# A change to a kernel

A Trainium2 kernel in Tile. Each change is traced through the code before it is run; then its result is given, and at the end why.

## The inputs

From the reference program:

~~~python
D_MODEL = 1024
BATCH = 1
SEQ = 1024
DEPTH = 2
GRID_W = 64
CTX_LEN = 256
D_MIX = D_MODEL
HEAD_DIM = 64
POOL_GROUPS = 4
POOL_WINDOWS = (2, 4, 8, 16)
POOL_DIM = D_MIX // 4
POOL_GROUP_DIM = POOL_DIM // POOL_GROUPS
NA_HEADS = (D_MIX - POOL_DIM) // 2 // HEAD_DIM
NA_DIM = NA_HEADS * HEAD_DIM
NA_KH = 8
NA_KW = 16
RET_HEADS = (D_MIX - POOL_DIM - NA_DIM) // HEAD_DIM
RET_DIM = RET_HEADS * HEAD_DIM
RET_CHUNK = 128
D_FF = 2816
CONV_W = 3
ROPE_BASE = 10000.0
ROT_QUARTER = HEAD_DIM // 4
EPS = 1e-6
NEG_INF = -1e30
IN_SIZES = (POOL_DIM, NA_DIM, NA_DIM, NA_DIM, RET_DIM, RET_DIM, RET_DIM, RET_DIM)
IN_DIM = sum(IN_SIZES)
SPLIT_POINTS = tuple(int(s) for s in np.cumsum(IN_SIZES)[:-1])
kernel_name = "hybrid_pool_na_retention_dit"
_drawn_inputs = setup_inputs
def setup_inputs(seed: int = 0) -> dict:
    key = jax.random.key(seed)
    ks = jax.random.split(key, 24)
    f32 = jnp.float32
    nrm = lambda k, shape, s: jax.random.normal(k, shape, f32) * s
    exps_f = 5.0 + jnp.arange(RET_HEADS, dtype=f32)[None, :] + 0.25 * jax.random.uniform(ks[11], (DEPTH, RET_HEADS), f32)
    exps_b = 5.0 + jnp.arange(RET_HEADS, dtype=f32)[None, :] + 0.25 * jax.random.uniform(ks[12], (DEPTH, RET_HEADS), f32)
    return {
        "x": nrm(ks[0], (BATCH, SEQ, D_MODEL), 1.0),
        "c": nrm(ks[1], (BATCH, D_MODEL), 1.0),
        "ctx": nrm(ks[2], (BATCH, CTX_LEN, D_MODEL), 1.0),
        "c_ctx": nrm(ks[3], (D_MODEL,), 1.0),
        "w_mod": nrm(ks[4], (DEPTH, D_MODEL, 6 * D_MODEL), 0.5 * D_MODEL ** -0.5),
        "b_mod": nrm(ks[5], (DEPTH, 6 * D_MODEL), 0.02),
        "norm1_g": 1.0 + nrm(ks[6], (DEPTH, D_MODEL), 0.02),
        "w_in": nrm(ks[7], (DEPTH, D_MODEL, IN_DIM), D_MODEL ** -0.5),
        "pool_w": nrm(ks[8], (DEPTH, POOL_GROUPS, POOL_GROUP_DIM, POOL_GROUP_DIM), POOL_GROUP_DIM ** -0.5),
        "pool_scale": 1.0 + nrm(ks[9], (DEPTH, POOL_DIM), 0.1),
        "na_rpb": nrm(ks[10], (DEPTH, NA_HEADS, 2 * NA_KH - 1, 2 * NA_KW - 1), 0.1),
        "ret_decay_fwd": jnp.log1p(-jnp.exp2(-exps_f)),
        "ret_decay_bwd": jnp.log1p(-jnp.exp2(-exps_b)),
        "ret_gn_g": 1.0 + nrm(ks[13], (DEPTH, RET_DIM), 0.02),
        "w_out": nrm(ks[14], (DEPTH, D_MIX, D_MODEL), D_MIX ** -0.5),
        "norm2_g": 1.0 + nrm(ks[15], (DEPTH, D_MODEL), 0.02),
        "w_up": nrm(ks[16], (DEPTH, D_MODEL, 2 * D_FF), D_MODEL ** -0.5),
        "conv_w": nrm(ks[17], (DEPTH, CONV_W, 2 * D_FF), CONV_W ** -0.5),
        "conv_b": nrm(ks[18], (DEPTH, 2 * D_FF), 0.02),
        "w_down": nrm(ks[19], (DEPTH, D_FF, D_MODEL), D_FF ** -0.5),
        "final_g": 1.0 + nrm(ks[20], (D_MODEL,), 0.02),
    }
def setup_inputs(seed=0):
    import zlib
    import numpy as np
    out = dict(_drawn_inputs(seed))
    spreads = {}
    factors = {'norm1_g': 7.067,
     'pool_scale': 2.9,
     'na_rpb': 22.856,
     'ret_gn_g': 8.0,
     'norm2_g': 6.207,
     'conv_b': 6.985,
     'final_g': 8.755}
    for name, (base, spread) in spreads.items():
        noise = np.random.default_rng([zlib.crc32(name.encode()), seed]).standard_normal(out[name].shape)
        drawn = base * np.exp(spread * noise) if base else spread * noise
        out[name] = __import__('jax').numpy.asarray(drawn.astype(out[name].dtype))
    for name, factor in factors.items():
        out[name] = (out[name] * factor).astype(out[name].dtype)
    return out
~~~

## The kernel

This version passes the check below. Parts that the changes do not touch are left out, as marked.

~~~python
from contextlib import ExitStack
import concourse.bass as bass
import concourse.tile as tile
from concourse import mybir
from concourse._compat import with_exitstack
F32 = mybir.dt.float32
F32R = mybir.dt.float32r
AF = mybir.ActivationFunctionType
ALU = mybir.AluOpType
AX = mybir.AxisListType
PSUM = bass.MemoryType.PSUM
DRAM = bass.MemoryType.DRAM
D = 1024
T = 1024
C = 256
N = T + C
KT = 8
DEPTH = 2
HEADS = 6
# ... lines 20 to 23 left out
PARTS = ((0, 512), (512, 512), (1024, 256))
# ... lines 25 to 27 left out
CP_N1, CP_N2, CP_BM, CP_PS, CP_GN, CP_CW, CP_CB, CP_END = 0, 8, 16, 64, 66, 69, 201, 245
@with_exitstack
def tile_trunk(ctx, tc, xT, ctxT, cc, w_mod, colp, w_in, pool_bd, rpbU, lgp, w_out, w_up, w_down, fing,
               ident_in, dmat, rope, poolc, out):
    nc = tc.nc
    cst = ctx.enter_context(tc.tile_pool(name="cst", bufs=1))
    xp = ctx.enter_context(tc.tile_pool(name="xp", bufs=8))
    wp = ctx.enter_context(tc.tile_pool(name="wp", bufs=2))
    dram = ctx.enter_context(tc.tile_pool(name="dram", bufs=1, space=DRAM))
    ident = cst.tile([128, 128], F32, name="ident")
    ones = cst.tile([128, 128], F32, name="ones")
# ... lines 39 to 45 stand in the diff
    r_dram = dram.tile([8, 128, N], F32, name="r_dram")
# ... lines 47 to 60 stand in the diff
            for cd in conds:
                acc = mod[l][cd][:, i:i + 1]
                bm = cp[l][:, CP_BM + i:CP_BM + i + 1]
                if cd == conds[-1]:
                    nc.vector.tensor_tensor_reduce(wm, wm, sc[:, cd], 1.0, bm, ALU.mult, ALU.add, acc)
                    continue
                for j in range(2):
                    sl = slice(512 * j, 512 * j + 512)
                    nc.vector.tensor_tensor_reduce(junk, wm[:, sl], sc[:, cd, sl], 1.0, acc if j else bm, ALU.mult, ALU.add, acc)
    def affine(l, which, cd):
# ... lines 71 to 84 stand in the diff
            ffn += [w_up[l, 2 * f], w_up[l, 2 * f + 1]]
            if f % 2 == 0 and f:
                ffn += [w_down[l, f - 2], w_down[l, f - 1]]
        plan += [(v, 2 + (i % 3 == 2)) for i, v in enumerate(ffn + [w_down[l, NF - 2], w_down[l, NF - 1]])]
    xpool = [None]
    def weights():
        while len(made) < len(plan):
            src, kind = plan[len(made)]
            if kind == 3 and xpool[0] is None or len(made) >= used[0] + (3 if kind > 1 else 2):
                break
            made.append(load_weights(src, xpool[0] if kind == 3 else wp, kind == 1))
        used[0] += 1
        return made[used[0] - 1]
    def load_weights(src, pool, qk):
        raw = wp.tile([128, KT, 128], F32, tag="raw", name="wraw")
        nc.sync.dma_start(raw.rearrange("p a b -> p (a b)"), src)
        nb = 2 if pool is wp else 1
        wh = pool.tile([128, KT, 128], F32R, tag="wh", name="wh", bufs=nb)
        wl = pool.tile([128, KT, 128], F32R, tag="wl", name="wl", bufs=nb)
        if qk:
            nc.scalar.mul(wh[:, :, 0:64], raw[:, :, 0:64], 0.125)
# ... lines 106 to 108 left out
        else:
            flat = "p a b -> p (a b)"
# ... lines 111 to 114 left out
        wh, wl = w
# ... lines 116 to 127 left out
        nc.vector.tensor_tensor(xl, src, xh.bitcast(F32), op=ALU.subtract)
        return xh, xl
    class Sums:
# ... lines 131 to 136 left out
        def add(self, h):
            if self.first:
                nc.scalar.activation(self.acc, h, AF.Square)
                self.first = False
                return
            sq = self.pool.tile([128, self.n], F32, tag="nt", name="sq", bufs=3)
            nc.scalar.activation(sq, h, AF.Square)
            nc.gpsimd.tensor_tensor(self.acc, self.acc, sq, op=ALU.add)
        def rstd(self, psp, ta, tb):
            m = self.n // 128
            ps = psp.tile([128, 4], F32, tag=ta, name="nps")
# ... lines 148 to 153 left out
            pb = psp.tile([128, 512], F32, tag=tb, name="npb")
# ... lines 155 to 158 left out
    def modulated(l, which, part, hs, pb, pool):
# ... lines 160 to 163 left out
        res = []
        for k in range(KT):
# ... lines 166 to 169 left out
            nc.vector.scalar_tensor_tensor(xl, t, B[:, k:k + 1], xh.bitcast(F32), op0=ALU.add, op1=ALU.subtract)
            res.append((xh, xl))
        return res
    def mixing(l, X, mp):
        nparts = 3
        last = l == DEPTH - 1
        yt = {}
        psp = mp.enter_context(tc.tile_pool(name=f"psm{l}", bufs=2, space=PSUM, reuse_waits="tile"))
        yparts = (0, 1) if last else (0, 1, 2)
        def feed(body, parts=(0, 1, 2)):
            w = weights()
            for part in parts:
                o, n = PARTS[part]
                ps = psp.tile([128, 512], F32, tag="g", name="gps", bufs=2)
                gemm(ps, w, X, part)
                body(ps[:, :n], part, o, n)
        def nbr():
            st = ExitStack()
            qk = st.enter_context(tc.tile_pool(name=f"qk{l}", bufs=2, reuse_waits="tile"))
# ... lines 189 to 194 stand in the diff
                    nc.gpsimd.memset(P[r][i], 0.0)
                    nc.gpsimd.memset(comb[r][i].rearrange("p a b c -> p (a b c)"), NEG)
            def v_body(store):
                vt = store["vt"]
                def body(ps, part, o, n):
                    if part < 2:
                        dst = vt[:, 0:T].rearrange("p (g r c) -> p r g c", r=16, c=8)[:, 8 * part:8 * part + 8]
                        nc.scalar.copy(dst, ps.rearrange("p (r g c) -> p r g c", r=8, c=8))
                    else:
                        nc.scalar.copy(vt[:, T:N], ps)
                return body
            def v_finish(store):
                vt = store["vt"]
                V = [ap.tile([128, 10, 128], F32R, tag="V", name="V", bufs=3) for _ in range(2)]
                for b0 in (8, 0, 4):
                    m = min(4, 10 - b0)
                    pt = psp.tile([128, 4, 2, 64], F32, tag="t", name="vps", bufs=2)
                    for j in range(m):
                        nc.tensor.transpose(pt[:, j], vt[:, (b0 + j) * 128:(b0 + j + 1) * 128], ident)
                    for hh in range(2):
                        hi = V[hh][:, b0:b0 + m, 0:64]
# ... lines 216 to 220 left out
            def qk_body(tl):
                qs, kh, kl = tl
                def body(ps, part, o, n):
                    if part < 2:
                        qv = [qs[i:i + 64, 0:T].rearrange("p (n r c) -> p r n c", r=16, c=16)[:, 8 * part:8 * part + 8] for i in (0, 64)]
                        khv, klv = [[t[i:i + 64, 0:T].rearrange("p (g r c) -> p r g c", r=16, c=8)[:, 8 * part:8 * part + 8]
                                     for i in (0, 64)] for t in (kh, kl)]
                        sq = ps[0:64].rearrange("p (r n c) -> p r n c", r=8, c=16)
                        sk = ps[64:128].rearrange("p (r g c) -> p r g c", r=8, c=8)
                    else:
                        qv = [qs[i:i + 64, T:N] for i in (0, 64)]
                        khv, klv = [[t[i:i + 64, T:N] for i in (0, 64)] for t in (kh, kl)]
                        sq, sk = ps[0:64], ps[64:128]
                    nc.scalar.copy(qv[0], sq)
                    nc.scalar.copy(khv[1], sk)
                    nc.scalar.copy(khv[0], sk)
                    nc.vector.tensor_tensor(qv[1], sq, qv[0].bitcast(F32), op=ALU.subtract)
                    nc.vector.tensor_tensor(klv[1], sk, khv[1].bitcast(F32), op=ALU.subtract)
                    nc.vector.tensor_tensor(klv[0], sk, khv[1].bitcast(F32), op=ALU.subtract)
# ... lines 240 to 252 left out
            def attend(h, tl, V, y):
                qs, kh, kl = tl
                hh = h % 2
                blocks = [0, 1, 2, 3] + ([] if last else [4])
                for n in blocks:
# ... lines 258 to 265 left out
                    pc = psp.tile([128, 2, 256], F32, tag="sc", name="pc", bufs=1)
# ... lines 267 to 298 left out
                    for t0 in range(0, nt, 2):
                        m = min(2, nt - t0)
                        pt = psp.tile([128, 2, 2, 128], F32, tag="t", name="pt", bufs=2)
# ... lines 302 to 306 left out
                        src = pt.rearrange("p j r q -> p j (r q)")[:, :m]
# ... lines 308 to 314 left out
                    rows = slice(hh * 64, hh * 64 + 64)
                    oth = slice(64 - hh * 64, 128 - hh * 64)
                    if loc:
                        dst = y[rows, 0:T].rearrange("p (r n c) -> p r n c", n=4, c=16)[:, :, n]
                        pov = po.rearrange("p (r c) -> p r c", c=16)
                    else:
                        dst = y[rows, T:N]
                        pov = po
                    nc.scalar.copy(dst, pov[oth])
                    nc.vector.tensor_tensor(dst, pov[rows], dst, op=ALU.add)
            rest = [list(range(16 + 6 * j, min(48, 22 + 6 * j))) for j in range(6)]
            def filler(j):
                i = fillers[j]
                t = ap.tile([128, N], F32, tag="vt", name="ft", bufs=1)
                ps_parts = yparts if i >= 21 else (0, 1, 2)
                def body(ps, part, o, n):
                    nc.scalar.mul(t[:, o:o + n], ps, 0.125 if 12 <= i < 15 else 1.0)
                feed(body, ps_parts)
                w = T if ps_parts == (0, 1) else N
                nc.sync.dma_start(r_dram[j, :, :w], t[:, :w])
            y = V = None
            for h in range(HEADS):
                if h % 2 == 0:
                    store = {"vt": ap.tile([128, N], F32, tag="vt", name="vt", bufs=1)}
                    feed(v_body(store))
                    V = v_finish(store)
                tl = qk_tiles()
                feed(qk_body(tl))
                load_comb(h)
# ... lines 344 to 350 stand in the diff
                if h % 2 == 0:
                    y = ap.tile([128, N], F32, tag="y", name="y", bufs=1)
                attend(h, tl, V, y)
                if h % 2 == 1:
                    w = N if not last else T
                    nc.sync.dma_start(y_dram[h // 2, :, :w], y[:, :w])
            for j in (5, 6, 7):
                filler(j)
            st.close()
        def ret():
            st = ExitStack()
            yp = mp.enter_context(tc.tile_pool(name=f"yp{l}", bufs=1, reuse_waits="tile"))
# ... lines 363 to 439 stand in the diff
                nc.gpsimd.tensor_tensor(dst[:, 0:T], t[:, 0:T], rope_sb[:, 0], op=ALU.mult)
                nc.vector.tensor_tensor(u, u, rope_sb[:, 1], op=ALU.mult)
# ... lines 442 to 453 stand in the diff
                    for j in range(m):
# ... lines 455 to 558 stand in the diff
        return yt, psp
    def layer(l, X, hsrc):
        last = l == DEPTH - 1
        parts = (0, 1) if last else (0, 1, 2)
        mp = ExitStack()
        yt, psp = mixing(l, X, mp)
        nap = mp.enter_context(tc.tile_pool(name=f"nap{l}", bufs=1, reuse_waits="tile"))
        for p in range(5):
            y = nap.tile([128, N], F32, name=f"yna{p}")
            w = T if last else N
            nc.sync.dma_start(y[:, :w], y_dram[p, :, :w])
            yt[(2, 3, 4, 0, 1)[p]] = y
        Y = [[split(yt[k][:, PARTS[part][0]:PARTS[part][0] + PARTS[part][1]], part) for part in parts] for k in range(KT)]
        fp = ExitStack()
        hp = fp.enter_context(tc.tile_pool(name=f"hp{l}", bufs=1, side="right", reuse_waits="tile"))
        mp.close()
        npl = fp.enter_context(tc.tile_pool(name=f"np{l}", bufs=2, reuse_waits="tile"))
        psf = fp.enter_context(tc.tile_pool(name=f"psf{l}", bufs=2, space=PSUM, reuse_waits="tile"))
        h = [hp.tile([128, T if last else N], F32, name=f"h{k}") for k in range(KT)]
        def hv(k, part):
            o, n = PARTS[part]
# ... lines 580 to 586 left out
        def wo(o, part, w):
            ps = psf.tile([128, 512], F32, tag="d", name="ops")
# ... lines 589 to 598 left out
        for part in parts:
# ... lines 600 to 603 left out
        for part in parts:
            pb = sums[part].rstd(psf, "d", "n")
            res = modulated(l, 1, part, [hv(k, part) for k in range(KT)], pb, npl)
# ... lines 607 to 628 left out
        def gated(a, b):
            nc.scalar.activation(a, a, AF.Silu)
            nc.vector.tensor_tensor(a, a, b, op=ALU.mult)
            n = T if last else N
            gh = npl.tile([128, n], F32R, tag="gh", name="gh", bufs=2)
            gl = npl.tile([128, n], F32R, tag="gl", name="gl", bufs=2)
            nc.scalar.copy(gh, a)
            nc.vector.tensor_tensor(gl, a, gh.bitcast(F32), op=ALU.subtract)
            return gh, gl
        def down1(g, w, part, o, add):
            o0, pn = PARTS[part]
            cd = 1 if part == 2 else 0
            ps = psf.tile([128, 512], F32, tag="d", name="dps")
            for i in range(2):
                c0 = i * 512 + (o % 4) * 128
                wh, wl = [t.rearrange("p a b -> p (a b)")[:, c0:c0 + 128] for t in w]
                gh, gl = [t[:, o0:o0 + pn] for t in g[i]]
                nc.tensor.matmul(ps[:, :pn], wh, gh, start=i == 0, stop=False)
                nc.tensor.matmul(ps[:, :pn], wl, gh, start=False, stop=False)
                nc.tensor.matmul(ps[:, :pn], wh, gl, start=False, stop=i == 1)
# ... lines 649 to 655 stand in the diff
                for half in range(2):
                    w = weights()
                    for o in range(4 * half, 4 * half + 4):
                        for part in parts:
                            down1(g, w, part, o, False)
# ... lines 661 to 667 stand in the diff
            for o in range(KT):
                down1(g, ws[o // 4], part, o, True)
        xpool[0] = None
        if last:
            for part in parts:
                pb = sums[part].rstd(psf, "d", "n")
                o0, n = PARTS[part]
                for k in range(KT):
                    nc.vector.scalar_tensor_tensor(hv(k, part), hv(k, part), fg[:, k:k + 1], pb[:, :n], op0=ALU.mult, op1=ALU.mult)
# ... lines 677 to 683 left out
        for part in parts:
            pb = sums[part].rstd(psf, "d", "n")
            res = modulated(1, 0, part, [hv(k, part) for k in range(KT)], pb, npl)
            for k in range(KT):
                Xn[k][part] = res[k]
        for k in range(KT):
            nc.sync.dma_start(h_dram[:, k], h[k][:, 0:T])
        fp.close()
        return Xn
# ... lines 693 to 700 stand in the diff
            if o == 0:
                for k in range(KT):
                    for i in (8 + k, k):
                        wm = npl.tile([128, 1024], F32, tag="wm", name="wm", bufs=4)
                        pr = npl.tile([128, 1024], F32, tag="pr", name="pr", bufs=2)
                        nc.sync.dma_start(wm, w_mod[0, i])
                        nc.gpsimd.tensor_tensor(pr, wm, sc[:, 1], op=ALU.mult)
                        nc.scalar.activation(pr, pr, AF.Copy, accum_out=mod[0][1][:, i:i + 1])
                        nc.vector.tensor_tensor_reduce(wm, wm, sc[:, 0], 1.0, cp[0][:, CP_BM + i:CP_BM + i + 1], ALU.mult, ALU.add, mod[0][0][:, i:i + 1])
        for k in range(KT):
            nc.sync.dma_start(h[k][:, T:N], ctxT[k * 128:(k + 1) * 128])
        affine(0, 0, 0)
        nc.vector.tensor_tensor(mod[0][1][:, 0:16], mod[0][1][:, 0:16], cp[0][:, CP_BM:CP_BM + 16], op=ALU.add)
        affine(0, 0, 1)
        for part in range(3):
            o, n = PARTS[part]
            s = Sums(part, npl, acc[:, o:o + n])
            for k in range(KT):
                s.add(h[k][:, o:o + n])
            pb = s.rstd(ps0, "a", "b")
            res = modulated(0, 0, part, [h[k][:, o:o + n] for k in range(KT)], pb, npl)
            for k in range(KT):
                X[k][part] = res[k]
    def src0(k, dst):
        nc.sync.dma_start(dst[:, 0:T], xT[k * 128:(k + 1) * 128])
        nc.sync.dma_start(dst[:, T:N], ctxT[k * 128:(k + 1) * 128])
    def src1(k, dst):
        nc.sync.dma_start(dst, h_dram[:, k])
    X = layer(0, X, src0)
    layer(1, X, src1)
_INS = ["xT", "ctxT", "cc", "w_mod", "colp", "w_in", "pool_bd", "rpbU", "lgp", "w_out", "w_up", "w_down", "fing",
        "ident", "dmat", "rope", "poolc"]
# ... lines 733 to 747 stand in the diff
    for p in range(128):
        d = p % 64
        t = (pos // 64 if d < 32 else pos % 64).astype(np.float32)
        ang = (t * inv[d % 16]).astype(np.float32).astype(np.float64)
        rope[0, p] = np.cos(ang)
        rope[1, p] = np.sin(ang) * (-1.0 if d % 32 < 16 else 1.0)
    poolc = np.zeros((128, 2, 17), np.float32)
# ... lines 755 to 762 left out
    return {"ident": np.eye(128, dtype=np.float32), "dmat": dm, "rope": rope, "poolc": poolc}
def _layout(np, a):
    o = {}
    col = lambda v: np.swapaxes(v.reshape(v.shape[:-1] + (-1, 128)), -1, -2)
# ... lines 767 to 776 left out
    wi = a["w_in"]
    cols = [wi[..., 1024:1408]]
    for h in range(HEADS):
        cols += [wi[..., 256 + 64 * h:320 + 64 * h], wi[..., 640 + 64 * h:704 + 64 * h]]
    cols += [wi[..., 1408:1792], wi[..., 1792:2176], wi[..., 2176:2560], wi[..., 2560:2944], wi[..., 0:256]]
    o["w_in"] = tiles(np.concatenate(cols, axis=-1))
    bd = np.zeros((DEPTH, 2, 128, 128), np.float32)
# ... lines 784 to 786 left out
    o["pool_bd"] = bd
    u = np.full((DEPTH, HEADS, 16, 15, 80), NEG, np.float32)
# ... lines 789 to 791 left out
    o["rpbU"] = u.reshape(DEPTH, HEADS, 16, 15, 10, 8).transpose(0, 1, 2, 4, 3, 5)
    f, b = a["ret_decay_fwd"], a["ret_decay_bwd"]
    lg = np.zeros((DEPTH, 128, 24), np.float32)
    lg[:, :, 0:6] = f[:, None]
# ... lines 796 to 806 stand in the diff
    o["w_up"] = tiles(up)
    dn = a["w_down"].reshape(DEPTH, NF // 2, 2, 128, 2, 512).transpose(0, 1, 4, 3, 2, 5)
    o["w_down"] = dn.reshape(DEPTH, NF, 128, D)
    o["fing"] = col(a["final_g"])
    o.update(_constants(np))
    return o
def kernel(**inputs):
# ... lines 814 to 821 left out
    for name in _INS:
        a = _np.ascontiguousarray(laid[name])
        arrays[f"in_{name}_dram"] = a
        args.append(nc.dram_tensor(f"in_{name}_dram", a.shape, _mybir.dt.from_np(a.dtype), kind="ExternalInput").ap())
    args.append(nc.dram_tensor("out_0_dram", (D, T), F32, kind="ExternalOutput").ap())
# ... lines 827 to 830 left out
~~~

## The check

Each version is built for the chip and then run in the instruction-level simulator with its race detector on. The run must end, and the outputs must be finite and agree with the reference within bounds. A version can fail by a data race, a semaphore race, a deadlock, NaN or inf, wrong values, a read of memory that it has not written, or a refusal by the build. The simulator fills memory that was never written with NaN and refuses most reads of bytes that still belong to an earlier tile. Tile gives a tile its slot at its first write; tiles of one tag take their slots in the order in which the code first writes them, while other ready work may be reordered; a deadlock over slots is found when the kernel is built.

## Change 1, to the kernel above

~~~diff
--- before.py
+++ after.py
@@ -39,7 +39,6 @@
     nhalf = cst.tile([128, 4], F32, name="nhalf")
     cp = [cst.tile([128, CP_END], F32, name=f"cp{l}") for l in range(DEPTH)]
     fg = cst.tile([128, KT], F32, name="fg")
-    sc = cst.tile([128, 2, D], F32, name="sc")
     mod = [[cst.tile([128, 48], F32, name=f"mod{l}{i}") for i in range(2)] for l in range(DEPTH)]
     aff = [[cst.tile([128, 16], F32, name=f"aff{l}{i}") for i in range(2)] for l in range(DEPTH)]
     y_dram = dram.tile([5, 128, N], F32, name="y_dram")
@@ -47,14 +46,17 @@
     h_dram = dram.tile([128, KT, T], F32, name="h_dram")
     nc.vector.memset(ones, 1.0)
     nc.vector.memset(nhalf, -0.5)
-    nc.sync.dma_start(sc, bass.AP(cc.tensor, cc.offset, [[0, 128], [1, 2 * D]]))
     nc.sync.dma_start(ident, ident_in)
     for l in range(DEPTH):
         nc.sync.dma_start(cp[l], colp[l])
     nc.sync.dma_start(fg, fing)
-    nc.scalar.activation(sc, sc, AF.Silu)
+    sc_dram = dram.tile([1, 2 * D], F32, name="sc_dram")
+    def load_sc(pool):
+        t = pool.tile([128, 2, D], F32, tag="sc", name="sc", bufs=1)
+        nc.sync.dma_start(t, bass.AP(sc_dram.tensor, sc_dram.offset, [[0, 128], [1, 2 * D]]))
+        return t
     junk = cst.tile([128, 512], mybir.dt.bfloat16, name="junk")
-    def mods(l, idx, conds):
+    def mods(l, idx, conds, sc):
         for i in idx:
             wm = wp.tile([128, 1024], F32, tag="raw", name="wm")
             nc.sync.dma_start(wm, w_mod[l, i])
@@ -71,14 +73,14 @@
         g = cp[l][:, CP_N1 if which == 0 else CP_N2:][:, :KT]
         s = mod[l][cd][:, 24 * which + 8:24 * which + 16]
         nc.vector.scalar_tensor_tensor(aff[l][cd][:, 8 * which:8 * which + 8], s, 1.0, g, op0=ALU.add, op1=ALU.mult)
-    fillers = (12, 15, 13, 16, 14, 17, 21, 22)
+    fillers = (21, 22, 12, 15, 13, 16, 14, 17)
     plan, made, used = [], [], [0]
     for l in range(DEPTH):
         for h in range(HEADS):
             plan += ([(w_in[l, h // 2], 0)] if h % 2 == 0 else []) + [(w_in[l, 3 + h], 1)]
             if h > 0:
                 plan.append((w_in[l, fillers[h - 1]], 0))
-        plan += [(w_in[l, i], 0) for i in fillers[5:] + (9, 10, 11, 18, 19, 20)]
+        plan += [(w_in[l, i], 0) for i in fillers[5:] + (9, 10, 18, 11, 19, 20)]
         plan += [(w_out[l, o], 0) for o in range(KT)]
         ffn = []
         for f in range(NF):
@@ -189,6 +191,7 @@
             ap = st.enter_context(tc.tile_pool(name=f"ap{l}", bufs=2, reuse_waits="tile"))
             fx = st.enter_context(tc.tile_pool(name=f"fx{l}", bufs=1, reuse_waits="tile"))
             P = [[fx.tile([128, 768], F32, name=f"P{r}{i}") for i in range(2)] for r in range(2)]
+            sc = load_sc(fx) if l == 0 else None
             comb = [[fx.tile([128, 10, 12, 8], F32, name=f"cb{r}{i}") for i in range(2)] for r in range(2)]
             for r in range(2):
                 for i in range(2):
@@ -344,7 +347,7 @@
                 if h > 0:
                     filler(h - 1)
                 if l == 0:
-                    mods(0, rest[h], (0, 1))
+                    mods(0, rest[h], (0, 1), sc)
                     if h == 5:
                         for cd in range(2):
                             affine(0, 1, cd)
@@ -363,77 +366,73 @@
             rp = st.enter_context(tc.tile_pool(name=f"rp{l}", bufs=1, reuse_waits="tile"))
             nch = 8 if last else 10
             chs = list(range(8)) + ([] if last else [8, 9])
-            pbd = rp.tile([128, 2, 128], F32, tag="at", name="pbd", bufs=2)
-            nc.sync.dma_start(pbd, pool_bd[l].rearrange("t p d -> p t d"))
+            rope_sb = rp.tile([128, 2, T], F32, name="rope_sb")
+            nc.sync.dma_start(rope_sb, rope.rearrange("a p t -> p a t"))
             pcs = rp.tile([128, 2, 17], F32, name="pcs")
             nc.sync.dma_start(pcs, poolc)
+            lg = rp.tile([128, 24], F32, name="lg")
+            nc.sync.dma_start(lg, lgp[l])
             PADX = 8
             W = T + C + 4 * PADX
-            def pool_tile(i):
-                pb = rp.tile([128, W], F32, tag="kr", name="pb")
-                sa = rp.tile([128, W], F32, tag="rw", name="sa", bufs=2)
-                sb = rp.tile([128, W], F32, tag="qr", name="sb")
-                offs = {0: PADX, 1: PADX + 512, 2: T + 3 * PADX}
-                nc.vector.memset(pb[:, 0:PADX], 0.0)
-                nc.vector.memset(pb[:, PADX + T:T + 3 * PADX], 0.0)
-                nc.vector.memset(pb[:, W - PADX:W], 0.0)
-                if last:
-                    nc.vector.memset(pb[:, T + 3 * PADX:W - PADX], 0.0)
-                nc.sync.dma_start(pb[:, PADX:PADX + T], r_dram[6 + i, :, 0:T])
+            offs = {0: PADX, 1: PADX + 512, 2: T + 3 * PADX}
+            low, high = slice(0, 64), slice(64, 128)
+            def pool_mean(i):
+                pb = rp.tile([128, W], F32, tag="rw", name="pb", bufs=2)
+                sa = rp.tile([128, W], F32, tag="kr", name="sa", bufs=2)
+                sb = rp.tile([128, W], F32, tag="kr", name="sb", bufs=2)
+                nc.gpsimd.memset(pb[:, 0:PADX], 0.0)
+                nc.gpsimd.memset(pb[:, PADX + T:T + 3 * PADX], 0.0)
+                nc.gpsimd.memset(pb[:, W - PADX:W] if not last else pb[:, T + 3 * PADX:W], 0.0)
+                nc.sync.dma_start(pb[:, PADX:PADX + T], r_dram[i, :, 0:T])
                 if not last:
-                    nc.sync.dma_start(pb[:, T + 3 * PADX:W - PADX], r_dram[6 + i, :, T:N])
-                g = nc.gpsimd
-                g.memset(sa, 0.0)
-                g.memset(sb, 0.0)
-                g.tensor_tensor(sa[:, 1:W], pb[:, 0:W - 1], pb[:, 1:W], op=ALU.add)
+                    nc.sync.dma_start(pb[:, T + 3 * PADX:W - PADX], r_dram[i, :, T:N])
+                add = lambda o, a, b: nc.vector.tensor_tensor(o, a, b, op=ALU.add)
                 if i == 0:
-                    g.tensor_tensor(sb[64:128, 1:W - 1], sa[64:128, 0:W - 2], sa[64:128, 2:W], op=ALU.add)
-                    g.tensor_copy(sb[0:64], sa[0:64])
-                    S = sb
+                    add(sa[:, 1:W], pb[:, 0:W - 1], pb[:, 1:W])
+                    add(sb[high, 2:W - 1], sa[high, 1:W - 2], sa[high, 3:W])
+                    srcs = ((low, sa), (high, sb))
                 else:
-                    g.tensor_tensor(sb[:, 1:W - 1], sa[:, 0:W - 2], sa[:, 2:W], op=ALU.add)
-                    g.tensor_tensor(sa[:, 2:W - 2], sb[:, 0:W - 4], sb[:, 4:W], op=ALU.add)
-                    g.tensor_tensor(sb[64:128, 4:W - 4], sa[64:128, 0:W - 8], sa[64:128, 8:W], op=ALU.add)
-                    g.tensor_copy(sb[0:64], sa[0:64])
-                    S = sb
-                for (a, n) in ((PADX, T), (T + 3 * PADX, C))[:1 if last else 2]:
-                    nc.vector.tensor_tensor(S[:, a:a + 8], S[:, a:a + 8], pcs[:, i, 0:8], op=ALU.mult)
-                    nc.vector.tensor_tensor(S[:, a + n - 8:a + n], S[:, a + n - 8:a + n], pcs[:, i, 8:16], op=ALU.mult)
-                nc.vector.scalar_tensor_tensor(S, S, pcs[:, i, 16:17], pb, op0=ALU.mult, op1=ALU.subtract)
-                y = rp.tile([128, N], F32, tag="vv", name="y")
+                    add(sa[:, 1:W], pb[:, 0:W - 1], pb[:, 1:W])
+                    add(sb[:, 2:W - 1], sa[:, 1:W - 2], sa[:, 3:W])
+                    add(sa[:, 4:W - 3], sb[:, 2:W - 5], sb[:, 6:W - 1])
+                    add(sb[high, 8:W - 7], sa[high, 4:W - 11], sa[high, 12:W - 3])
+                    srcs = ((low, sa), (high, sb))
+                for rows, S in srcs:
+                    for (a, n) in ((PADX, T), (T + 3 * PADX, C))[:1 if last else 2]:
+                        nc.vector.tensor_tensor(S[rows, a:a + 8], S[rows, a:a + 8], pcs[rows, i, 0:8], op=ALU.mult)
+                        nc.vector.tensor_tensor(S[rows, a + n - 8:a + n], S[rows, a + n - 8:a + n], pcs[rows, i, 8:16], op=ALU.mult)
+                        nc.vector.scalar_tensor_tensor(pb[rows, a:a + n], S[rows, a:a + n], pcs[rows, i, 16:17], pb[rows, a:a + n], op0=ALU.mult, op1=ALU.subtract)
+                return pb
+            def pool_out(i, pb):
+                pbd = rp.tile([128, 128], F32, tag="pbd", name="pbd", bufs=1)
+                nc.sync.dma_start(pbd, pool_bd[l, i])
+                y = rp.tile([128, N], F32, tag="vv", name="y", bufs=1)
                 for part in yparts:
                     o, n = PARTS[part]
                     ps = psp.tile([128, 512], F32, tag="o", name="pps", bufs=1)
-                    nc.tensor.matmul(ps[:, :n], pbd[:, i], S[:, offs[part]:offs[part] + n], start=True, stop=True)
+                    nc.tensor.matmul(ps[:, :n], pbd, pb[:, offs[part]:offs[part] + n], start=True, stop=True)
                     nc.scalar.mul(y[:, o:o + n], ps[:, :n], cp[l][:, CP_PS + i:CP_PS + i + 1])
                 w = T if last else N
                 nc.sync.dma_start(y_dram[3 + i, :, :w], y[:, :w])
-            pool_tile(0)
-            pool_tile(1)
-            dm = rp.tile([128, 770], F32, tag="kd", name="dm")
-            nc.sync.dma_start(dm, dmat)
-            lg = rp.tile([128, 24], F32, name="lg")
-            nc.sync.dma_start(lg, lgp[l])
             M = rp.tile([128, HEADS, 128], F32, name="M")
-            qtf = rp.tile([128, 3, 128], F32, name="qtf")
-            qtb = rp.tile([128, 3, 128], F32, name="qtb")
             kdec = rp.tile([128, 2, HEADS], F32, name="kdec")
-            cdec = rp.tile([128, HEADS], F32, name="cdec")
-            for h in range(HEADS):
-                e = rp.tile([128, 128], F32, tag="d2", name="e", bufs=1)
-                nc.scalar.activation(M[:, h], dm[:, 0:128], AF.Exp, scale=lg[:, h:h + 1])
-                nc.scalar.activation(e, dm[:, 256:384], AF.Exp, scale=lg[:, 6 + h:7 + h])
-                nc.gpsimd.tensor_tensor(M[:, h], M[:, h], dm[:, 128:256], op=ALU.mult)
-                nc.gpsimd.tensor_tensor(e, e, dm[:, 384:512], op=ALU.mult)
-                nc.gpsimd.tensor_tensor(M[:, h], M[:, h], e, op=ALU.add)
-            for p in range(3):
-                nc.scalar.activation(qtf[:, p], dm[:, 512:640], AF.Exp, scale=lg[:, 12 + p:13 + p])
-                nc.scalar.activation(qtb[:, p], dm[:, 640:768], AF.Exp, scale=lg[:, 15 + p:16 + p])
-            for d in range(2):
-                nc.scalar.activation(kdec[:, d], lg[:, 6 * d:6 * d + 6], AF.Exp, scale=dm[:, 768 + d:769 + d])
-            nc.scalar.activation(cdec, lg[:, 18:24], AF.Exp, scale=128.0)
-            rope_sb = rp.tile([128, 2, T], F32, name="rope_sb")
-            nc.sync.dma_start(rope_sb, rope.rearrange("a p t -> p a t"))
+            qdec = rp.tile([128, 2, HEADS], F32, name="qdec")
+            cdec = rp.tile([128, 6], F32, name="cdec")
+            def tables():
+                dm = rp.tile([128, 516], F32, tag="ru", name="dm", bufs=1)
+                nc.sync.dma_start(dm, dmat)
+                for d in range(2):
+                    src = lg[:, 6 * d:6 * d + 6]
+                    nc.scalar.activation(kdec[:, d], src, AF.Exp, scale=dm[:, 512 + d:513 + d])
+                    nc.scalar.activation(qdec[:, d], src, AF.Exp, scale=dm[:, 514 + d:515 + d])
+                nc.scalar.activation(cdec, lg[:, 12:18], AF.Exp, scale=128.0)
+                for h in range(HEADS):
+                    e = rp.tile([128, 128], F32, tag="d2", name="e", bufs=1)
+                    nc.scalar.activation(M[:, h], dm[:, 0:128], AF.Exp, scale=lg[:, h:h + 1])
+                    nc.scalar.activation(e, dm[:, 256:384], AF.Exp, scale=lg[:, 6 + h:7 + h])
+                    nc.gpsimd.tensor_tensor(M[:, h], M[:, h], dm[:, 128:256], op=ALU.mult)
+                    nc.gpsimd.tensor_tensor(e, e, dm[:, 384:512], op=ALU.mult)
+                    nc.gpsimd.tensor_tensor(M[:, h], M[:, h], e, op=ALU.add)
             def rotary(dst, t, parts):
                 u = rp.tile([128, T], F32, tag="ru", name="ru", bufs=1)
                 nc.vector.stream_shuffle(u, t[:, 0:T], [(j + 16) % 32 for j in range(32)])
@@ -442,12 +441,23 @@
                 nc.gpsimd.tensor_tensor(dst[:, 0:T], dst[:, 0:T], u, op=ALU.add)
                 if 2 in parts:
                     nc.scalar.copy(dst[:, T:N], t[:, T:N])
-            def pair(p):
-                kr = rp.tile([128, N], F32, tag="kr", name="kr")
+            def keys(p):
+                kr = rp.tile([128, N], F32, tag="kr", name="kr", bufs=2)
                 t = rp.tile([128, N], F32, tag="rw", name="kw", bufs=2)
-                nc.sync.dma_start(t, r_dram[2 * p])
+                nc.sync.dma_start(t, r_dram[2 + 2 * p])
+                vr = rp.tile([128, N], F32, tag="rw", name="vw", bufs=2)
+                nc.sync.dma_start(vr, r_dram[3 + 2 * p])
                 rotary(kr, t, (0, 1, 2))
-                kd = rp.tile([128, 10, 2, 2, 64], F32, tag="kd", name="kd")
+                vv = rp.tile([128, 10, 128], F32, tag="vv", name="vv", bufs=1)
+                kd = rp.tile([128, 10, 2, 2, 64], F32, tag="kd", name="kd", bufs=1)
+                S = rp.tile([128, 10, 2, 64], F32, tag="S", name="S", bufs=1)
+                for b0 in (8, 0, 4):
+                    m = min(4, 10 - b0)
+                    pt = psp.tile([128, 4, 128], F32, tag="t", name="vps2", bufs=2)
+                    for j in range(m):
+                        nc.tensor.transpose(pt[:, j], vr[:, (b0 + j) * 128:(b0 + j + 1) * 128], ident)
+                    nc.scalar.copy(vv[:, b0:b0 + m], pt[:, :m])
+                pks = {}
                 for b0 in (8, 0, 4):
                     m = min(4, 10 - b0)
                     pt = psp.tile([128, 4, 2, 64], F32, tag="t", name="kps", bufs=2)
@@ -455,104 +465,110 @@
                         nc.tensor.transpose(pt[:, j], kr[:, (b0 + j) * 128:(b0 + j + 1) * 128], ident)
                     for hh in range(2):
                         for d in range(2):
-                            dd = d if hh == 0 else 1 - d
                             s = kdec[:, d, 2 * p + hh:2 * p + hh + 1]
                             if d == 0:
-                                nc.scalar.mul(kd[:, b0:b0 + m, hh, dd], pt[:, :m, hh], s)
+                                nc.scalar.mul(kd[:, b0:b0 + m, hh, d], pt[:, :m, hh], s)
                             else:
-                                nc.vector.tensor_scalar(kd[:, b0:b0 + m, hh, dd], pt[:, :m, hh], s, None, op0=ALU.mult)
-                vr = rp.tile([128, N], F32, tag="rw", name="vw", bufs=2)
-                nc.sync.dma_start(vr, r_dram[2 * p + 1])
-                vv = rp.tile([128, 10, 128], F32, tag="vv", name="vv")
-                for b0 in (8, 0, 4):
+                                nc.vector.tensor_scalar(kd[:, b0:b0 + m, hh, d], pt[:, :m, hh], s, None, op0=ALU.mult)
+                    pk = psp.tile([128, 4, 2, 64], F32, tag="sc" if b0 == 8 else "s", name="pk", bufs=1 if b0 == 8 else 2)
+                    for j in range(m):
+                        for hh in range(2):
+                            for d in range(2):
+                                nc.tensor.matmul(pk[hh * 64:hh * 64 + 64, j, d], kd[:, b0 + j, hh, d], vv[:, b0 + j, hh * 64:hh * 64 + 64], start=True, stop=True)
+                    for j in range(m):
+                        pks[b0 + j] = pk[:, j]
+                orders = ((8, 9, 0, 1, 2, 3, 4, 5, 6, 7), (9, 8, 7, 6, 5, 4, 3, 2, 1, 0))
+                for d in range(2):
+                    nc.vector.memset(S[:, orders[d][0], d], 0.0)
+                for i in range(9):
+                    for d in range(2):
+                        a, b = orders[d][i], orders[d][i + 1]
+                        nc.vector.scalar_tensor_tensor(S[:, b, d], S[:, a, d], cdec[:, 3 * d + p:3 * d + p + 1], pks[a][:, d], op0=ALU.mult, op1=ALU.add)
+                return kr, vv, S
+            def query():
+                t = rp.tile([128, N], F32, tag="rw", name="qw", bufs=2)
+                def body(ps, part, o, n):
+                    nc.scalar.copy(t[:, o:o + n], ps)
+                feed(body, yparts)
+                qr = rp.tile([128, N], F32, tag="qr", name="qr", bufs=1)
+                rotary(qr, t, yparts)
+                return qr
+            def gate():
+                sg = rp.tile([128, N], F32, tag="sg", name="sg", bufs=2)
+                def body(ps, part, o, n):
+                    nc.scalar.activation(sg[:, o:o + n], ps, AF.Silu)
+                feed(body, yparts)
+                return sg
+            def mix(p, kr, vv, S, qr):
+                res = []
+                for b0 in (0, 4) if last else (8, 0, 4):
                     m = min(4, 10 - b0)
-                    pt = psp.tile([128, 4, 128], F32, tag="t", name="vps2", bufs=2)
-                    for j in range(m):
-                        nc.tensor.transpose(pt[:, j], vr[:, (b0 + j) * 128:(b0 + j + 1) * 128], ident)
-                    nc.scalar.copy(vv[:, b0:b0 + m], pt[:, :m])
-                SS = []
-                for hh in range(2):
-                    h = 2 * p + hh
-                    fr = slice(0, 64) if hh == 0 else slice(64, 128)
-                    br = slice(64, 128) if hh == 0 else slice(0, 64)
-                    pk = psp.tile([128, 8, 64], F32, tag="s", name="pk", bufs=2)
-                    pkc = psp.tile([128, 2, 64], F32, tag="sc", name="pkc", bufs=1)
-                    for c in (8, 9, 0, 1, 2, 3, 4, 5, 6, 7):
-                        dst = pk[:, c] if c < 8 else pkc[:, c - 8]
-                        nc.tensor.matmul(dst, kd[:, c, hh].rearrange("p a b -> p (a b)"), vv[:, c, hh * 64:hh * 64 + 64], start=True, stop=True)
-                    S = rp.tile([128, 10, 64], F32, tag=f"S{hh}", name="S")
-                    for rows, order in ((fr, (8, 9, 0, 1, 2, 3, 4, 5, 6, 7)), (br, (9, 8, 7, 6, 5, 4, 3, 2, 1, 0))):
-                        nc.vector.memset(S[rows, order[0]], 0.0)
-                        for a, b in zip(order[:-1], order[1:]):
-                            src = pk[rows, a] if a < 8 else pkc[rows, a - 8]
-                            nc.vector.scalar_tensor_tensor(S[rows, b], S[rows, a], cdec[rows, h:h + 1], src, op0=ALU.mult, op1=ALU.add)
-                    SS.append(S)
-                qr = rp.tile([128, N], F32, tag="qr", name="qr")
-                t2 = rp.tile([128, N], F32, tag="rw", name="qw", bufs=2)
-                def qbody(ps, part, o, n):
-                    nc.scalar.copy(t2[:, o:o + n], ps)
-                feed(qbody, yparts)
-                rotary(qr, t2, yparts)
-                nq = nch * 128
-                QD2 = rp.tile([128, 2, N], F32, tag="kd", name="QD")
-                QD = []
-                for hh in range(2):
-                    q = QD2[:, hh]
-                    rows = slice(hh * 64, hh * 64 + 64)
-                    oth = slice(64 - hh * 64, 128 - hh * 64)
-                    src = qr[rows, :nq].rearrange("p (c i) -> p c i", i=128)
-                    for d, tb in ((rows, qtf), (oth, qtb)):
-                        tbl = tb[rows, p].unsqueeze(1).to_broadcast([64, nch, 128])
-                        eng = nc.gpsimd if d == rows else nc.vector
-                        eng.tensor_tensor(q[d, :nq].rearrange("p (c i) -> p c i", i=128), src, tbl, op=ALU.mult)
-                    QD.append(q)
-                yn = yp.tile([128, N], F32, name=f"yret{p}")
-                for b0 in (0, 4) if last else (0, 4, 8):
-                    m = min(4, 10 - b0)
+                    g = 2 * m
+                    tm = rp.tile([128, 4, 2, 64], F32, tag="tm", name="tm", bufs=2)
                     AT = []
                     for hh in range(2):
+                        h = 2 * p + hh
                         rows = slice(hh * 64, hh * 64 + 64)
                         pa = psp.tile([128, 4, 128], F32, tag="s", name="pa", bufs=2)
                         for j in range(m):
                             sl = slice((b0 + j) * 128, (b0 + j + 1) * 128)
                             nc.tensor.matmul(pa[:, j], kr[rows, sl], qr[rows, sl], start=True, stop=True)
                         at = rp.tile([128, 4, 128], F32, tag="at", name="at", bufs=2)
-                        nc.vector.tensor_tensor(at[:, :m], pa[:, :m], M[:, 2 * p + hh].unsqueeze(1).to_broadcast([128, m, 128]), op=ALU.mult)
+                        nc.vector.tensor_tensor(at[:, :m], pa[:, :m], M[:, h].unsqueeze(1).to_broadcast([128, m, 128]), op=ALU.mult)
                         AT.append(at)
+                        pf = psp.tile([128, 4, 2, 64], F32, tag="sc", name="pf", bufs=1)
+                        for j in range(m):
+                            c = b0 + j
+                            nc.tensor.matmul(pf[:, j], qr[rows, c * 128:(c + 1) * 128], S[rows, c].rearrange("p d e -> p (d e)"), start=True, stop=True)
+                        nc.scalar.mul(tm[:, :m, hh], pf[:, :m, 0], qdec[:, 0, h:h + 1])
+                        nc.vector.scalar_tensor_tensor(tm[:, :m, hh], pf[:, :m, 1], qdec[:, 1, h:h + 1], tm[:, :m, hh], op0=ALU.mult, op1=ALU.add)
                     py = psp.tile([128, 4, 2, 64], F32, tag="o", name="py", bufs=1)
                     for j in range(m):
-                        c = b0 + j
                         for hh in range(2):
-                            nc.tensor.matmul(py[:, j, hh], AT[hh][:, j], vv[:, c, hh * 64:hh * 64 + 64], start=True, stop=False)
-                            nc.tensor.matmul(py[:, j, hh], QD[hh][:, c * 128:(c + 1) * 128], SS[hh][:, c], start=False, stop=True)
-                    pyv = py[:, :m].rearrange("p j h e -> p (j h) e")
-                    g = 2 * m
+                            nc.tensor.matmul(py[:, j, hh], AT[hh][:, j], vv[:, b0 + j, hh * 64:hh * 64 + 64], start=True, stop=True)
+                    flat = lambda t: t[:, :m].rearrange("p j h e -> p (j h) e")
+                    nc.vector.tensor_tensor(flat(tm), flat(py), flat(tm), op=ALU.add)
                     mu = rp.tile([128, 8], F32, tag="mu", name="mu", bufs=2)
                     va = rp.tile([128, 8], F32, tag="va", name="va", bufs=2)
-                    dd = rp.tile([128, 8, 64], F32, tag="dd", name="dd", bufs=2)
                     d2 = rp.tile([128, 8, 64], F32, tag="d2", name="d2", bufs=1)
-                    nc.vector.tensor_reduce(mu[:, :g], pyv, AX.X, ALU.add)
+                    nc.vector.tensor_reduce(mu[:, :g], flat(tm), AX.X, ALU.add)
                     nc.vector.tensor_scalar(mu[:, :g], mu[:, :g], 1.0 / 64, None, op0=ALU.mult)
-                    nc.vector.tensor_tensor(dd[:, :g], pyv, mu[:, :g].unsqueeze(2).to_broadcast([128, g, 64]), op=ALU.subtract)
-                    nc.scalar.activation(d2[:, :g], dd[:, :g], AF.Square)
+                    nc.gpsimd.tensor_tensor(flat(tm), flat(tm), mu[:, :g].unsqueeze(2).to_broadcast([128, g, 64]), op=ALU.subtract)
+                    nc.scalar.activation(d2[:, :g], flat(tm), AF.Square)
                     nc.vector.tensor_reduce(va[:, :g], d2[:, :g], AX.X, ALU.add)
                     nc.vector.tensor_scalar(va[:, :g], va[:, :g], 1.0 / 64, EPS, op0=ALU.mult, op1=ALU.add)
-                    nh8 = nhalf[:, 0:1].to_broadcast([128, g])
-                    nc.gpsimd.tensor_tensor(va[:, :g], va[:, :g], nh8, op=ALU.pow)
-                    nc.vector.tensor_tensor(dd[:, :g], dd[:, :g], va[:, :g].unsqueeze(2).to_broadcast([128, g, 64]), op=ALU.mult)
+                    nc.gpsimd.tensor_tensor(va[:, :g], va[:, :g], nhalf[:, 0:1].to_broadcast([128, g]), op=ALU.pow)
+                    nc.gpsimd.tensor_tensor(flat(tm), flat(tm), va[:, :g].unsqueeze(2).to_broadcast([128, g, 64]), op=ALU.mult)
                     pt = psp.tile([128, 4, 128], F32, tag="t", name="yps", bufs=2)
                     for j in range(m):
-                        nc.tensor.transpose(pt[:, j], dd[:, 2 * j:2 * j + 2].rearrange("p h e -> p (h e)"), ident)
-                    nc.scalar.mul(yn[:, b0 * 128:(b0 + m) * 128], pt[:, :m].rearrange("p j t -> p (j t)"), cp[l][:, CP_GN + p:CP_GN + p + 1])
-                yt[5 + p] = yn
-            for p in range(3):
-                pair(p)
-            for p in range(3):
-                def gbody(ps, part, o, n, p=p):
-                    sg = rp.tile([128, 512], F32, tag="sg", name="sg", bufs=2)
-                    nc.scalar.activation(sg[:, :n], ps, AF.Silu)
-                    nc.vector.tensor_tensor(yt[5 + p][:, o:o + n], yt[5 + p][:, o:o + n], sg[:, :n], op=ALU.mult)
-                feed(gbody, yparts)
+                        nc.tensor.transpose(pt[:, j], tm[:, j].rearrange("p h e -> p (h e)"), ident)
+                    nc.scalar.mul(yn[p][:, b0 * 128:(b0 + m) * 128], pt[:, :m].rearrange("p j t -> p (j t)"), cp[l][:, CP_GN + p:CP_GN + p + 1])
+            def finish(p, sg):
+                for part in yparts:
+                    o, n = PARTS[part]
+                    nc.gpsimd.tensor_tensor(yn[p][:, o:o + n], yn[p][:, o:o + n], sg[:, o:o + n], op=ALU.mult)
+                yt[5 + p] = yn[p]
+            yn = [yp.tile([128, N], F32, name=f"yret{p}") for p in range(3)]
+            pms = [pool_mean(0)]
+            tables()
+            kk = keys(0)
+            q = query()
+            pool_out(0, pms[0])
+            pm1 = pool_mean(1)
+            mix(0, *kk, q)
+            kk = keys(1)
+            pool_out(1, pm1)
+            q = query()
+            sg0 = gate()
+            mix(1, *kk, q)
+            finish(0, sg0)
+            kk = keys(2)
+            q = query()
+            sg1 = gate()
+            mix(2, *kk, q)
+            finish(1, sg1)
+            sg2 = gate()
+            finish(2, sg2)
             st.close()
         nbr()
         ret()
@@ -649,7 +665,8 @@
             nc.vector.scalar_tensor_tensor(hv(o, part), ps[:, :pn], mod[l][cd][:, 40 + o:41 + o], hv(o, part), op0=ALU.mult, op1=ALU.add)
             if add:
                 sums[part].add(hv(o, part))
-        g, prev = [], None
+        g = []
+        sc = load_sc(npl) if l == 0 else None
         for f in range(NF):
             ab = [conv(f, 0), conv(f, 1)]
             if f % 2 == 0 and f:
@@ -661,7 +678,7 @@
                 g = []
             g.append(gated(*ab))
             if l == 0:
-                mods(1, (f, f + 8) if f < 8 else list(range(16 + 3 * (f - 8), min(48, 19 + 3 * (f - 8)))), (0, 1) if f < 8 else (0,))
+                mods(1, (f, f + 8) if f < 8 else list(range(16 + 3 * (f - 8), min(48, 19 + 3 * (f - 8)))), (0, 1) if f < 8 else (0,), sc)
         ws = [weights(), weights()]
         sums = new_sums()
         for part in parts:
@@ -693,8 +710,13 @@
     X = [[None] * 3 for _ in range(KT)]
     with tc.tile_pool(name="h0", bufs=1) as hp, tc.tile_pool(name="n0", bufs=2) as npl, \
             tc.tile_pool(name="ps0", bufs=2, space=PSUM) as ps0:
+        sc0 = hp.tile([128, 2, D], F32, name="sc0")
+        nc.sync.dma_start(sc0, bass.AP(cc.tensor, cc.offset, [[0, 128], [1, 2 * D]]))
         h = [hp.tile([128, N], F32, name=f"h0{k}") for k in range(KT)]
         acc = hp.tile([128, N], F32, name="acc0")
+        sc = npl.tile([128, 2, D], F32, tag="sc", name="sc", bufs=1)
+        nc.scalar.activation(sc, sc0, AF.Silu)
+        nc.sync.dma_start(sc_dram, sc[0:1].rearrange("p a b -> p (a b)"))
         for o, n in PARTS[:2]:
             for k in range(KT):
                 nc.sync.dma_start(h[k][:, o:o + n], xT[k * 128:(k + 1) * 128, o:o + n])
@@ -733,15 +755,15 @@
 def _constants(np):
     i = np.arange(128)
     diff = i[None, :] - i[:, None]
-    dm = np.zeros((128, 770), np.float32)
+    dm = np.zeros((128, 516), np.float32)
     dm[:, 0:128] = np.maximum(diff, 0)
     dm[:, 128:256] = diff >= 0
     dm[:, 256:384] = np.maximum(-diff, 0)
     dm[:, 384:512] = diff <= 0
-    dm[:, 512:640] = i + 1
-    dm[:, 640:768] = 128 - i
-    dm[:, 768] = 127 - i
-    dm[:, 769] = i
+    dm[:, 512] = 127 - i
+    dm[:, 513] = i
+    dm[:, 514] = i + 1
+    dm[:, 515] = 128 - i
     pos = np.arange(T)
     inv = (np.float32(10000.0) ** (-np.arange(16, dtype=np.float32) / np.float32(16))).astype(np.float32)
     rope = np.zeros((2, 128, T), np.float32)
@@ -796,11 +818,8 @@
     lg[:, :, 6:12] = b[:, None]
     for hh in range(2):
         r = slice(64 * hh, 64 * hh + 64)
-        q = slice(64 - 64 * hh, 128 - 64 * hh)
         lg[:, r, 12:15] = f[:, None, hh::2]
         lg[:, r, 15:18] = b[:, None, hh::2]
-        lg[:, r, 18 + hh::2] = f[:, None, hh::2]
-        lg[:, q, 18 + hh::2] = b[:, None, hh::2]
     o["lgp"] = lg
     o["w_out"] = tiles(a["w_out"])
     up = a["w_up"].reshape(DEPTH, D, 2, NF, 128).transpose(0, 1, 3, 2, 4).reshape(DEPTH, D, 2 * DFF)
~~~

### Trace

1. The hunks, in order.
   - `cst`: the tile `sc` (2×1024 fp32, 8 KiB per partition) goes.
   - `sc_dram` `[1, 2*D]` and `load_sc(pool)` are added, and `mods` takes `sc`.
   - `fillers` becomes (21,22,12,15,13,16,14,17), and the plan tail becomes 9,10,18,11,19,20.
   - `nbr`: `sc = load_sc(fx)` for layer 0, passed to `mods`.
   - `ret`, pool branch: split into `pool_mean` (tags rw, kr) and `pool_out` (tags pbd, vv, PSUM o).
   - `ret`, tables: `dm` is 516 wide on tag ru, with `qdec` and a `cdec` of 6 columns.
   - `ret`, retention: `keys`, `query`, `gate`, `mix`, `finish` on tags kr(2), rw(2), vv(1), kd(1), S(1), qr(1), sg(2), at(2), tm(2), and PSUM t, s, sc, o(1). A new call order follows.
   - `layer`: `load_sc(npl)`, and `prev` goes.
   - Start: `sc0`, Silu, and a store to `sc_dram`.
   - `_constants` and `lgp`: column moves.

2. Does the weight stream still match its consumers? The h loop consumes fillers[0..4]=21,22,12,15,13, then fillers[5:]=16,14,17. `filler(j)` stores `r_dram[j]`, so rows 0 and 1 hold the pool inputs and rows 2..7 hold k0,v0,k1,v1,k2,v2. `keys(p)` reads 2+2p and 3+2p: p=0 gives 2,3; p=1 gives 4,5; p=2 gives 6,7. `pool_mean(i)` reads row i. In the last layer i>=21 takes `yparts` and stores only T columns, and `pool_mean` then reads only 0:T. The `ret` feeds run query(9), query(10), gate(18), query(11), gate(19), gate(20), which is the tail exactly.

3. Who writes `sc_dram` before `load_sc` reads it? `nc.sync.dma_start(sc_dram, sc[0:1]...)` stands in the startup block, and the loads are traced later in `nbr` and `layer`. The read uses a hand-built `bass.AP(sc_dram.tensor, sc_dram.offset, ...)`. Its 2048 elements with a step-0 row repeat are inside the tile. Whether the tracker maps this AP back to the tile is not settled by a printed line, so a small doubt stays. `fx` gains the 8 KiB that `cst` loses. The startup pools gain a net 8 KiB, and their total cannot be formed.

4. Pool sums, W=1312. `sa[1:W]` uses all of pb: pads 0:8, 1032:1048 and 1304:1312 are zeroed, and data fills 8:1032 and 1048:1304. For the last layer 1048:1312 is zeroed. i=0: `sb[high,2:W-1]` has W-3 elements, as do `sa[1:W-2]` and `sa[3:W]`. i=1: `sa[4:W-3]` has W-7 elements and reads sb 2..W-2, all written. `sb[high,8:W-7]` has W-15 elements and reads sa 4..W-4, all written by the previous line. Consumers take 8:1032 and 1048:1304, and 1303 is below W-7=1305. Windows 2, 4, 8, 16 stay centred as before. Both SBUF inputs of each add share their start partition, so the quadrant hazard in the Trainium skill's VectorE page does not arise.

5. Decay columns. `dm` 512..515 hold 127-i, i, i+1, 128-i. `kdec` uses 512/513 and `qdec` uses 514/515, with lg columns 0:6 and 6:12. `cdec` comes from lg 12:18, and column 3*d+p is f for d=0 and b for d=1, with head 2p+hh on rows 64hh. S rows 64hh come from `pk[hh*64:...]`, so head and rows agree. The scan starts with zero at chunk 8 (d=0) and chunk 9 (d=1), then makes nine updates each. All ten chunks are written per direction.

6. PSUM. `pk` for b0=8 takes sc(1), and 0 and 4 take s(2), so all three can live until the scan ends. Each `start=True` group there closes at once, so cleared has_written bits harm nothing. `pf` for hh=0 and hh=1 are separate tiles on a one-slot tag, so row tiles at 0 and 64 do not write one bank together.

7. Tags with long-lived tiles come next. Tag rw(2): pb0, kw0, vw0, qw0, pb1. pb0 lives until `pool_out(0)`. kw0 is freed by its rotary and gives vw0 its slot, vw0 is freed by transposes, and qw0 follows. That chain needs nothing from `pool_out`, provided a freed slot is taken from the free pool.

8. Tag kr(2): sa0, sb0, kr0, sa1, sb1. kr0 is needed by `mix(0)` as `kr[rows, sl]`. sa1 takes the other slot, and sb1 then needs kr0's slot, which opens after the `pa` matmuls of `mix(0)`. Those are traced later but do not read sb1, so reordering alone could still clear this. Does `mix(0)` get to run?

9. Tag vv has one slot. `keys(0)` first writes `vv = rp.tile(..., tag="vv", bufs=1)` at `nc.scalar.copy(vv[:, b0:b0 + m], ...)`. `pool_out(0, pms[0])` is called before `mix(0, *kk, q)`, and it makes `y = rp.tile([128, N], F32, tag="vv", name="y", bufs=1)`, the same pool and tag. y's first write is `nc.scalar.mul(y[:, o:o + n], ps[:, :n], ...)`. It needs vv0 released. vv0's last readers are in `mix(0)`: `nc.tensor.matmul(py[:, j, hh], AT[hh][:, j], vv[:, b0 + j, ...])`.

10. Can those `py` matmuls run ahead of y? `py` takes PSUM tag "o" with bufs=1. `pool_out(0)` takes the same tag for `ps`, once per part: three in layer 0. In code order the first writes on "o" are pps(part 0), pps(1), pps(2), then py. pps(part 0) is written by its matmul, as pb0 and pbd are ready. Its only reader is the `scalar.mul` into y. So:
    - y's write waits for vv0's slot;
    - vv0's release waits for the py matmuls;
    - py waits for tag "o", behind pps(0..2);
    - pps(0)'s release waits for y's write.

    The cycle is closed. Reordering other ready work does not open it, since both tags keep code order and each has one slot. Even if pps(0) had not yet been written, py still stands behind it.

11. Does a second slot exist under another declaration? Every `vv` request in `rp` says bufs=1 (`keys`, `pool_out`), and both `pps` and `py` say bufs=1 in `psp`. In the removed code `pool_tile` finished before any `pair` wrote vv, and each vv was consumed inside its own `pair`, so no such overlap existed. `pool_out(1, pm1)`, between `keys(1)` and `mix(1)`, repeats the cycle.

12. Remaining places. `mix` gives VectorE at most one PSUM input per instruction, and its GpSimd operations and those of `finish` touch only tm, mu, va, nhalf, yn and sg, all in SBUF.

13. Weighing: indices, constants and weight order hold. The AP on `sc_dram` is a possible doubt. The vv/"o" cycle in layer 0's `ret` is certain on every schedule that respects tag order, and it is found when slots are assigned at build. The forecast is a deadlock.

Verdict before the run: it deadlocks (chance of passing: 4 in 100).

### Result

The version deadlocked.

~~~text
DeadlockException: Deadlock detected!
Tile S_4735 (needed by I-4820, InstMemset from kernel.py::482) is waiting for a slot of tag 'S' (without tag= or offset=, a tile's tag is its name) of pool 'rp0' (bufs=1); all of that tag's slots are held by S_4334.
Tile pbd_4840 (needed by I-4841, InstDMACopy from kernel.py::408) is waiting for a slot of tag 'pbd' (without tag= or offset=, a tile's tag is its name) of pool 'rp0' (bufs=1); all of that tag's slots are held by pbd_4531.
Tile pps_4537 (needed by I-4538, InstMatmult from kernel.py::413) is waiting for a slot of tag 'o' of pool 'psm0' (bufs=1); all of that tag's slots are held by pps_4534.
Tile y_4533 (needed by I-4536, InstActivation from kernel.py::414) is waiting for a slot of tag 'vv' of pool 'rp0' (bufs=1); all of that tag's slots are held by vv_4332.
Tile wh_4948 (needed by I-4950, InstTensorCopy from kernel.py::113) is waiting for a slot of tag 'wh' (without tag= or offset=, a tile's tag is its name) of pool 'wp' (bufs=2); all of that tag's slots are held by wh_4442, wh_4856.
Tile kw_4723 (needed by I-4724, InstDMACopy from kernel.py::447) is waiting for a slot of tag 'rw' of pool 'rp0' (bufs=2); all of that tag's slots are held by pb_4256, pb_4544.
Tile wraw_5398 (needed by I-5399, InstDMACopy from kernel.py::102) is waiting for a slot of tag 'raw' of pool 'wp' (bufs=2); all of that tag's slots are held by wraw_4946, wraw_5306.
Tile at_4616 (needed by I-4617, InstTensorTensor from kernel.py::517) is waiting for a slot of tag 'at' (without tag= or offset=, a tile's tag is its name) of pool 'rp0' (bufs=2); all of that tag's slots are held by at_4572, at_4582.
Tile pa_4667 (needed by I-4668, InstMatmult from kernel.py::515) is waiting for a slot of tag 's' of pool 'psm0' (bufs=2); all of that tag's slots are held by pa_4611, pa_4625.
[cut]
~~~

## Trying a fix

Steps 9 and 10 found this fault: y_4533 waits for vv_4332 on 'vv', while pps_4537 waits behind pps_4534 on 'o'. Step 11's repeat in pool_out(1, pm1) needs the same cure: each pool_out must run when no later mix still needs the value tile.

~~~diff
--- before.py
+++ after.py
@@ -552,11 +552,11 @@
             pms = [pool_mean(0)]
             tables()
+            pool_out(0, pms[0])
             kk = keys(0)
             q = query()
-            pool_out(0, pms[0])
+            mix(0, *kk, q)
             pm1 = pool_mean(1)
-            mix(0, *kk, q)
+            pool_out(1, pm1)
             kk = keys(1)
-            pool_out(1, pm1)
             q = query()
             sg0 = gate()
~~~

Tag vv now runs y, vv0, y, vv1, and each tile's readers precede the next tile's writer. Tag o likewise serves pps before py. On kr, sa1 and sb1 follow mix(0). The weight order and space totals are unchanged. What remains is whatever the deadlock hid: the hand-built AP on sc_dram, and numerical slips in code that the build never finished. Chance of passing: 84 in 100.

The patched version passed the check.

The run confirms that the new call order passes the check; the patched version was not run on a chip. It cures the fault for the check. It gives up the places of `pool_out(0, pms[0])` between `keys(0)` and `mix(0)`, of `pool_mean(1)` ahead of `mix(0)`, and of `pool_out(1, pm1)` between `keys(1)` and `mix(1)`. "each pool_out must run" is too strong: a separate tag for `y` would also break the cycle, given space. No run tested any of these moves alone.

## Why change 1 failed

The stated rule decides the case: tiles of one tag are first written in code order, and reordering other ready work does not change that. Two one-slot tags were therefore asked for in opposite orders. The message prints that `y` waits for the value tile's slot and that the second `pps` waits for the first one's. That the value tile's release waits for the `py` matmuls, that `py` stands behind the `pps` tiles on tag o, and that the first `pps` is released only after the write of `y`, is read from the code. Before the change both pool tiles were finished ahead of the first `pair`, so no value tile was live when `y` was written.

On a chip. The build stops while the instructions are being ordered, so no program exists and nothing reaches a chip.

The trace in hindsight. Steps 9 and 10 decided it, and they hold. Recounted: three `pps` in layer 0, the W-3, W-7 and W-15 lengths, and the weight tail 9,10,18,11,19,20 all hold.

Step 3's doubt about `bass.AP(sc_dram.tensor, ...)` and its unformed startup space total are settled for the simulator and the build, because the patched version keeps that AP and the startup tiles unchanged. Step 8's worry over sb1 waiting for kr0's slot stays open, as the patch moves `pool_mean(1)` behind `mix(0)`. Step 11's repeat at `pool_out(1, pm1)` was not shown by a run of its own; in the patched version that call stands ahead of `keys(1)`. No finding rested on a left-out line.

To carry over. When a call is moved between the producer and the consumer of a tile, list each tag that it shares with either side, in SBUF and PSUM together, with its number of slots, and check that none of its first writes waits for a slot whose release stands behind a slot that the moved call itself holds or is to take first.
